# A change to a kernel

A Trainium2 kernel in raw Bass. Each change is traced through the code before it is run; then its result is given, and at the end why.

## The inputs

From the reference program:

~~~python
D_MODEL = 1024
BATCH = 1
SEQ = 512
DEPTH = 2
CHUNK = 64
N_MIXERS = 2
N_MLSTM = (DEPTH + 1) // 2
N_DIFF = DEPTH // 2
M_HEADS = 4
M_DK = D_MODEL // M_HEADS
M_DV = D_MODEL // M_HEADS
M_CONV = 4
M_IN_COLS = 2 * M_HEADS * M_DK + 2 * M_HEADS * M_DV + 2 * M_HEADS
D_HEADS = 8
D_HD = D_MODEL // (2 * D_HEADS)
D_VD = 2 * D_HD
D_IN_COLS = 3 * D_HEADS * D_VD
Q_BLOCK = 128
REL_BUCKETS = 32
REL_MAX_DIST = 128
D_FF = 2816
FFN_CONV = 3
LN_EPS = 1e-5
DEEPNORM_ALPHA = (2.0 * DEPTH) ** 0.25
DEEPNORM_BETA = (8.0 * DEPTH) ** -0.25
CTX_LEN = 256
GRID_W = 64
HEAD_DIM = 64
N_HEADS = D_MODEL // HEAD_DIM
CONV_CH = D_MODEL // 2
FOURIER_CH = D_MODEL // 2
FOURIER_GROUP = 64
CONV_WIDTH = 3
WIN_ROWS = 8
WIN_COLS = 16
D_FF_2 = 4 * D_MODEL
N_MOD = 6
EPS = 1e-6
_drawn_inputs = setup_inputs
def setup_inputs(seed=0):
    out = dict(first_inputs(seed))
    for name, value in second_inputs(seed + 1).items():
        if name != "x":
            out[name + "_2"] = value
    return out
def setup_inputs(seed=0):
    import zlib
    import numpy as np
    out = dict(_drawn_inputs(seed))
    spreads = {}
    factors = {'m_conv_b': 8.0,
     'm_norm_g': 8.0,
     'd_norm_g': 8.0,
     'f_conv_b': 5.436,
     'ctx_2': 24.464,
     'norm_mix_g_2': 5.683,
     'norm_mlp_g_2': 37.688,
     'na_q_g_2': 200.0,
     'na_k_g_2': 200.0,
     'na_rpb_2': 200.0,
     'c_ctx_2': 8.0,
     'na_w_qkv_2': 8.0,
     'na_w_out_2': 8.0}
    for name, (base, spread) in spreads.items():
        noise = np.random.default_rng([zlib.crc32(name.encode()), seed]).standard_normal(out[name].shape)
        drawn = base * np.exp(spread * noise) if base else spread * noise
        out[name] = __import__('jax').numpy.asarray(drawn.astype(out[name].dtype))
    for name, factor in factors.items():
        out[name] = (out[name] * factor).astype(out[name].dtype)
    return out
~~~

## The kernel

This version passes the check below. Parts that the changes do not touch are left out, as marked.

~~~python
from contextlib import ExitStack
import numpy as np
import concourse.bass as bass
from concourse import mybir
F32 = mybir.dt.float32
F32R = mybir.dt.float32r
ALU = mybir.AluOpType
ACT = mybir.ActivationFunctionType
AX = mybir.AxisListType.X
ds = bass.ds
P = 128
D = 1024
KT = D // P
T = 512
C = 256
TC = T + C
HALF_TC = TC // 2
# ... lines 18 to 22 left out
MH, DK = 4, 256
# ... lines 24 to 38 left out
def plan():
    phases, j0, kinds, adas = [], 0, {}, [16]
    def add(kind, n, layer, src, fill, nk=KT, ctx=False, ada=None, **more):
# ... lines 42 to 47 left out
        if ada is not None:
# ... lines 49 to 69 left out
    def mlp(layer, u_fill, h_fill, ctx, ada=None):
# ... lines 71 to 87 left out
    at, n = {}, 0
# ... lines 89 to 92 left out
        at[name] = (n, n + width)
# ... lines 94 to 105 left out
    def link(self, instruction):
        instruction.then_inc(self.semaphore, 1)
        self.count += 1
        self.engine.wait_ge(self.semaphore, self.offset + self.count)
# ... lines 110 to 115 left out
    if not (isinstance(value, int) and value <= 0):
        engine.wait_ge(semaphore, value)
def is_first(i):
    return isinstance(i, int) and i == 0
def rounds(engine, n, body, peel=False, steps=None, per=0):
    first = 0
    if peel:
        if steps:
            steps.enter(0, per)
        body(0)
        if steps:
            steps.leave(1)
        first = 1
    if n > first:
        with engine.Fori(first, n) as i:
            if steps:
                steps.enter(i - first if first else i, per)
            body(i)
            if steps:
                steps.leave(n - first)
def build(nc, a, out):
    with ExitStack() as stack:
        sem_made = {}
        def S(name):
            if name not in sem_made:
                sem_made[name] = stack.enter_context(nc.semaphore(name))
            return sem_made[name]
        KB = 1024
        base = (nc.sbuf_base + 511) // 512 * 512
        A_X = base
        A_CT = A_X + 16 * KB
# ... lines 147 to 153 stand in the diff
        A_C = A_T + 6 * KB
        def at(name, shape, offset, dtype=F32):
            return nc.alloc_sbuf_tensor_at(name, [P] + shape, dtype, offset=offset)
        XT = at("XT", [KT, T], A_X)
        CT = at("CT", [KT, C], A_CT)
        Hh = at("Hh", [KT, TC], A_B, F32R)
# ... lines 160 to 167 stand in the diff
        CSQ = at("CSQ", [C], A_U + 4 * KB)
        WH = at("WH", [4, KT, P], A_W, F32R)
        WL = at("WL", [4, KT, P], A_W + 16 * KB, F32R)
        RAW = at("RAW", [2, KT, P], A_RAW)
        ADA = at("ADA", [2, D], A_ADA)
        ADA0 = at("ADA0", [8, D], A_B + 16 * KB)
        RAW0 = [RAW[:, 0], RAW[:, 1]] + [ADA[:, u].rearrange("p (k n) -> p k n", k=KT) for u in range(2)]
        CB = at("CB", [2, D], A_CT)
        CB2 = at("CB2", [2, D], A_Y)
        AJ = at("AJ", [D], A_Y + 8 * KB)
        TT = at("TT", [2, TC], A_T)
        SB = [at("SB0", [TC], A_B + 21 * KB), at("SB1", [TC], A_B + 45 * KB)]
        UF = at("UF", [KT, TC], A_Y)
        SQ = at("SQ", [KT, T], A_U + 32 * KB)
        OH = at("OH", [KT, T], A_B, F32R)
        OL = at("OL", [KT, T], A_B + 16 * KB, F32R)
        o = A_C
        IDENT = at("IDENT", [P], o); o += 512
        MEAN = at("MEAN", [P], o); o += 512
        HALF = at("HALF", [P], o); o += 512
        TRI = at("TRI", [P], o); o += 512
        PRM = at("PRM", [NPRM], o); o += (4 * NPRM + 31) // 32 * 32
        MOD = at("MOD", [NADA, 2], o); o += 8 * NADA
        AD = at("AD", [4, 2], o); o += 32
        G2 = at("G2", [KT, 2], o); o += 64
        B2 = at("B2", [KT, 2], o); o += 64
        GATE = at("GATE", [KT, 2], o); o += 64
        COLS = at("COLS", [32], o); BSUM = at("BSUM", [2, 2], o); o += 128
        FLOOR = at("FLOOR", [16], o); o += 64
        SS = at("SS", [32], o); o += 128
        RSC = at("RSC", [32], o); BHL = at("BHL", [KT, 2, 2], o, F32R); o += 128
# ... lines 199 to 202 left out
        VX = at("VX", [4, MH, DK + 2], A_B + 32 * KB)
# ... lines 204 to 210 left out
        HN = at("HN", [4, D], A_U)
        WT = at("WT", [4, T], A_U + 40 * KB)
        PT = at("PT", [2, 4, T], A_U + 24 * KB)
        QD = at("QD", [16, T], A_B)
        VD = at("VD", [4, D], A_B + 32 * KB)
        STRIP = at("STRIP", [2, T], A_Y)
        DLAM = at("DLAM", [4 * DHD], A_Y + 4 * KB)
        DTMP = at("DTMP", [4 * DHD], A_Y + 5 * KB)
        PD = at("PD", [2, T], A_Y + 6 * KB)
        OD = at("OD", [2, 4, P], A_Y + 10 * KB)
        DSQ = at("DSQ", [P], A_Y + 14 * KB)
        ZD = at("ZD", [3, 2, T], A_U + 32 * KB)
        PTD = at("PTD", [2, T], A_U + 44 * KB)
        AXT = at("AXT", [TC], A_T)
        PRODW = T + C + 3
        APR = at("APR", [PRODW], A_Y + 12 * KB)
        ACV = at("ACV", [PRODW], A_Y + 16 * KB)
        FTT = at("FTT", [T // 2 + C // 2], A_Y)
        FP = at("FP", [TC], A_Y + 3 * KB)
        FG = at("FG", [6, 2 * P], A_Y + 6 * KB)
        YF = at("YF", [TC], A_Y + 20 * KB)
        FOD = at("FOD", [2, P], A_Y + 23 * KB)
        OH2 = at("OH2", [KT, TC], A_B, F32R)
        OL2 = at("OL2", [KT, TC], A_B + 24 * KB, F32R)
        DCS = at("DCS", [2 * P], A_ADA)
        DX = at("DX", [6, 2, P], A_ADA + KB)
        QN = at("QN", [KT, T], A_CT)
        QNl = at("QNl", [KT, T], A_CT, F32R)
        OHN = at("OHN", [KT, T], A_CT, F32R)
        VN = at("VN", [9, D], A_B + 8 * KB)
        KN = at("KN", [KT, TC], A_B + 44 * KB)
        KNl = at("KNl", [KT * TC + C], A_B + 44 * KB, F32R)
        OLN = at("OLN", [KT, TC], A_B + 44 * KB, F32R)
        NSQ = at("NSQ", [TC], A_B + 68 * KB)
        NRS = at("NRS", [2, TC], A_ADA)
        KNh = at("KNh", [2 * TC + C], A_T, F32R)
        QNh = at("QNh", [2, T], A_U, F32R)
        ZP = at("ZP", [3, 2, T], A_U + 4 * KB)
# ... lines 249 to 256 stand in the diff
        BANK += [stack.enter_context(nc.psum_tensor(f"bank{b}", [P, T], F32)) for b in range(4, 8)]
        def banks_of(p):
            if p["kind"] == "res" and p["layer"] == 1:
                return (0, 1, 2, 3)
            if p["layer"] == 3 and not p["ctx"] and p["kind"] != "na_v":
                return (0, 1, 2, 3)
            return (0, 1, 4, 7) if p["layer"] < 2 else (0, 1)
        FOURIER = ((BANK[4], BANK[5]), (BANK[6], BANK[7]))
        def turned_group(n, c):
            w = 2 * P if n else 4 * P
            return FOURIER[n][c][:, 0:w].rearrange("p (b q n) -> p b q n", q=2, n=64)
        def group_of(n, c):
            return FG[:, 4 * n:4 + 2 * n].rearrange("p b (q c n) -> p b q c n", q=2, c=2)[:, :, :, c]
        VT_BANKS = (((5, 6, 3, 0), (1, 4, 7, 2)), ((0, 1, 4, 5), (6, 7, 2, 3)))
        D_BACK = (2, 3, 2, 3, 2, 3, 4, 5)
        NA_S = ((6, 7), (0, 1))
        def nv_bank(engine, half, b):
            if b < 5:
                engine.wait_ge(S("nv_bank"), 5 * half + b + 1)
            else:
                engine.wait_ge(S("pe_job"), N_V + 4 * half + 4)
        def nv_tile(half, b):
            return VN[:, NA_VTILES.index(b * P) if b < 4 else 3 + b, half * T:(half + 1) * T]
        def two(ap):
            return ap.rearrange("p (a n) -> p a n", a=2)[:, :, 0:C]
        def na_keys(t, b):
            return slice(t * TC, t * TC + 2 * (C + NA_KEY0[b]))
        def bank_of(p, u):
            b = banks_of(p)
            return BANK[b[u % len(b)]]
        def pair_of(p, u):
            return PAIR[u % 2]
        def read_of(p, u):
            if p["ctx"]:
                return pair_of(p, u)[:, P:P + T], pair_of(p, u)[:, P + T:P + TC]
# ... lines 292 to 300 left out
        def brings_ada(p, i):
            return p["ada"] is not None and (p["ada"] not in ADA_GROUPS or p["groups"][0] <= i < p["groups"][1])
# ... lines 303 to 355 left out
        def _(sp):
# ... lines 357 to 388 left out
            for dst, name in ((IDENT, "ident"), (MEAN, "mean"), (HALF, "half"), (TRI, "tri")):
                sp.dma_start(dst[:], a[name]).then_inc(S("const_land"), 16)
            pending = None
            for n, p in enumerate(phases):
                def body(i, p=p, ada_before=None):
                    for u in range(4):
                        if not (p["j0"] == 0 and is_first(i)):
                            load_raw(i * 4 + (p["j0"] + u), u % 2)
                        if ada_before is not None:
# ... lines 398 to 408 left out
            if pending is not None:
# ... lines 410 to 429 left out
        def context_pool(pool, k, tiles):
            def gain(t):
                pool.wait_ge(S("c_mul"), 8 * k + t + 1)
                u = UF[:, t, T:TC]
                pool.tensor_scalar(u, u, G2[:, t, 1:2], B2[:, t, 1:2], ALU.mult, ALU.add).then_inc(S("c_normed"), 1)
# ... lines 435 to 441 left out
        def normed_low(pool, fill):
            for t in range(KT):
                pool.wait_ge(S("uf_done"), 8 * fill + t + 1)
                pool.tensor_tensor(U1l[:, t], UF[:, t, 0:T], U1h[:, t].bitcast(F32), ALU.subtract).then_inc(S("u_ready"), 1)
        @block.gpsimd
        def _(pool):
            def lo(j, s4, s2):
                pool.wait_ge(S("hi_done"), j + 1)
                pool.tensor_tensor(WL[:, s4], RAW[:, s2], WH[:, s4].bitcast(F32), ALU.subtract)\
# ... lines 451 to 479 left out
            def neighbourhood_pool():
                def low(t):
                    pool.wait_ge(S("n_hi"), t + 1)
                    pool.tensor_tensor(QNl[:, t], QN[:, t], QNh[:, t % 2].bitcast(F32), ALU.subtract)
                    pool.tensor_tensor(KNl[:, t * TC:(t + 1) * TC], KN[:, t], KNh[:, t % 2 * TC:(t % 2 + 1) * TC].bitcast(F32),
                                       ALU.subtract).then_inc(S("n_lo"), 1)
                def out_low(t):
                    pool.wait_ge(S("o_hi"), 16 + t + 1)
                    pool.tensor_tensor(OLN[:, t, 0:T], OF[:, t % 2], OHN[:, t].bitcast(F32), ALU.subtract).then_inc(S("o_ready"), 1)
                pool.wait_ge(S("pe_job"), N_V + 5)
                pool.memset(NB[:, 0:C], 0.0).then_inc(S("n_zero"), 1)
                low(0)
                low(1)
                for t in range(KT):
                    if t + 2 < KT:
                        low(t + 2)
                    out_low(t)
            before = None
            for n, p in enumerate(phases):
# ... lines 499 to 508 left out
                idx = ends_in_ln(before) if before is not None else None
                if idx is not None and idx != 3:
# ... lines 511 to 527 left out
                behind_ln = idx is not None and idx != 3
# ... lines 529 to 550 left out
        def ffn_lo(dve, tile, pair, half):
            dve.wait_ge(S("h_hi"), pair + 1)
            dve.tensor_tensor(flat(Hl[:, ds(tile, 1), 0:T]), TA2[:, half], flat(Hh[:, ds(tile, 1), 0:T]).bitcast(F32),
                              ALU.subtract).then_inc(S("h_ready"), 1)
# ... lines 555 to 575 left out
        def load_bias(act, t):
            o = C * (1 + t % 2 * 6)
            act.dma_start(NB[:, o:o + 6 * C], a["nbias"][t]).then_inc(S(f"nb_land{t % 2}"), 16)
# ... lines 579 to 633 left out
        def neighbourhood_act(act):
# ... lines 635 to 647 left out
            for i in range(NA_N):
# ... lines 649 to 654 left out
                act.activation(flat(PTN[:, i % 2]), JUNK[:], ACT.Copy).then_inc(S("n_pt"), 1)
# ... lines 656 to 663 left out
        def after_act(act, p, ln_act, rms_act, steps):
            what = norm_after(p)
            is_last = p is phases[-1]
            if what is None:
# ... lines 668 to 675 left out
        def _(act):
# ... lines 677 to 681 left out
            def diff_act(residual):
# ... lines 683 to 687 left out
                def copy_job(j, dst, scale=1.0):
                    act.wait_ge(S("pe_job"), j + 1)
                    act.activation(dst, BANK[j % 2][:], ACT.Copy, scale=scale).then_inc(S("bank_read"), 1)
# ... lines 691 to 756 left out
            def opening_tile(t):
                act.wait_ge(S(f"ada_begin{(2 * t + 1) % 8}"), 32 * (t // 4 + 1))
                act.wait_ge(S("g2_done"), t + 1)
                act.activation(U1h[:, t], XT[:, t], ACT.Identity, bias=B2[:, t, 0:1], scale=G2[:, t, 0:1]).then_inc(S("u_hi"), 1)
                act.activation(UF[:, t, 0:T], XT[:, t], ACT.Identity, bias=B2[:, t, 0:1], scale=G2[:, t, 0:1])\
# ... lines 762 to 779 left out
            def ln_act(p, idx):
# ... lines 781 to 787 left out
                for t in range(KT):
# ... lines 789 to 792 left out
                    else:
                        act.activation(U1h[:, t], XT[:, t], ACT.Identity, bias=B2[:, t, 0:1], scale=G2[:, t, 0:1])\
                            .then_inc(S("u_hi"), 1)
                        act.activation(UF[:, t, 0:T], XT[:, t], ACT.Identity, bias=B2[:, t, 0:1], scale=G2[:, t, 0:1])\
                            .then_inc(S("uf_done"), 1)
            def context_hi(k, t):
                act.wait_ge(S("c_normed"), 8 * k + t + 1)
                act.activation(Uh[:, t, T:TC], UF[:, t, T:TC], ACT.Copy).then_inc(S("uc_hi"), 1)
            def rms_act(k, p, ctx):
# ... lines 802 to 810 left out
                for t in range(KT):
# ... lines 812 to 816 left out
                    act.activation(Uh[:, t, 0:T], UF[:, t, 0:T], ACT.Identity, bias=B2[:, t, 0:1]).then_inc(S("u_hi"), 1)
# ... lines 818 to 835 left out
            def epilogue(i, p, u):
                bank_out(i, p, u)
                if ends_in_ln(p) is not None:
                    shifted_squares(ends_in_ln(p), i, u)
            def bank_out(i, p, u):
# ... lines 841 to 855 left out
                elif kind == "vt":
                    if u == 3:
# ... lines 858 to 860 left out
                        for b in range(4):
                            src, dst = BANK[VT_BANKS[p["layer"]][i][b]][:], VD[:, b, i * T:(i + 1) * T]
                            if p["layer"] == 0:
                                src, dst = src.rearrange("p (h n) -> p h n", h=2), VX[:, b, 2 * i:2 * i + 2, 0:DK]
                            act.activation(dst, src, ACT.Copy).then_inc(S("bank_read"), 1)
# ... lines 866 to 877 left out
                elif kind == "mlp_up":
# ... lines 879 to 882 left out
                    ins = act.activation(TT[:, u % 2, 0:T], SB[u][:, 0:T] if early else bank[:], ACT.Relu,
                                         bias=BSUM[:, u, 0:1] if early else 0.0)
                    if p["ctx"]:
                        ins = act.activation(TT[:, u % 2, T:TC], SB[u][:, T:TC] if early else cbank, ACT.Relu,
                                             bias=BSUM[:, u, 1:2] if early else 0.0)
# ... lines 888 to 893 left out
                elif kind == "res2" or (kind == "down" and p["last"] and p["layer"] == 2):
# ... lines 895 to 906 left out
                    ins = act.activation(token_view(k, Uh[:, jl, 0:T]), input_view(k, XT[:, jl]), ACT.Copy, scale=G2[:, jl, 0:1])
                    if k == 1:
                        ins = act.activation(Uh[:, jl, T:TC], CT[:, jl], ACT.Copy, scale=G2[:, jl, 1:2])
# ... lines 910 to 939 left out
                elif kind in ("na_q", "na_k"):
# ... lines 941 to 943 left out
                    if kind == "na_q" and is_first(i) and u < early_jobs(p):
                        act.wait_ge(S("early_done"), 3)
                        ins = act.activation(QN[:, u], bank[:], ACT.Identity, bias=BSUM[:, u, 0:1])
# ... lines 947 to 954 left out
            for n, p in enumerate(phases):
# ... lines 956 to 970 left out
                if first(p, "ab", 2):
                    for dst, name in ((DCS, "dcs"), (DX, "dx")):
                        act.dma_start(dst[:], a[name]).then_inc(S("table_land"), 16)
# ... lines 974 to 1025 left out
                if p is phases[-1]:
                    rounds(act, n_rounds - 1, body)
                    body(n_rounds - 1)
                elif p["kind"] in ("vt", "na_v") or norm_after(p) is not None and not first(p, "res", 1):
# ... lines 1030 to 1105 left out
        def values_pe(pe, p):
            for j in range(8):
# ... lines 1108 to 1114 left out
                for kk in range(2):
# ... lines 1116 to 1118 left out
                    for b in range(4):
                        for w in (WH, WL):
                            pe.matmul(BANK[banks[b]][:], U1h[:, k, b * P:(b + 1) * P], flat(w[:, i, 4 * kk:4 * kk + 4]),
                                      start=k == 0 and w is WH, stop=False)
# ... lines 1123 to 1266 left out
        def na_values_pe(pe, p, head_norm):
            for j in range(8):
                half, i = divmod(j, 4)
                pe.wait_ge(S("lo_done"), N_V + j + 1)
                for g, (kk, b) in enumerate([(kk, b) for kk in range(2) for b in ((0, 2, 5, 4, 1, 3) if j else (0, 1, 5, 4, 2, 3))]
# ... lines 1272 to 1287 left out
                    for m, (x, w) in enumerate(((Uh, WH), (Ul, WH), (Uh, WL))):
# ... lines 1289 to 1293 left out
        def neighbourhood_pe(pe):
# ... lines 1295 to 1304 left out
            def av(i):
# ... lines 1306 to 1316 left out
                for s, tile in enumerate((7, 8, v0, v1)):
                    for c in range(2):
                        mm = pe.matmul(BANK[4][64 * c:64 * c + 64, b * P:(b + 1) * P],
                                       VN[:, tile, (2 * t + c) * NHD:(2 * t + c + 1) * NHD],
                                       PTN[:, i % 2, c, s * P:(s + 1) * P], start=s == 0, stop=s == 3)
# ... lines 1322 to 1343 left out
        def _(pe):
# ... lines 1345 to 1396 left out
            def halves(p, u):
                if p["ctx"]:
                    return pair_of(p, u)[:, P:T], pair_of(p, u)[:, T:T + HALF_TC]
                return bank_of(p, u)[:], None
            def side_by_side(p):
                xh, xl = (U1h, U1l) if p["layer"] < 2 else (Uh, Ul)
# ... lines 1403 to 1406 left out
                w0 = HALF_TC if p["ctx"] else T
                def first_half(k):
                    pe.wait_ge(S("u_hi"), p["fill"] + k + 1)
                    for u in jobs:
                        for w in (WH, WL):
                            pe.matmul(halves(p, u)[0], w[:, u, k], xh[:, k, 0:w0], start=k == 0 and w is WH, stop=False)
                    pe.wait_ge(S("u_ready"), p["fill"] + k + 1)
                    for u in jobs:
                        mm = pe.matmul(halves(p, u)[0], WH[:, u, k], xl[:, k, 0:w0], start=False, stop=k == KT - 1)
                        if k == KT - 1 and not p["ctx"]:
                            mm.then_inc(S("pe_job"), 1)
                def second_half(k, us):
                    pe.wait_ge(S("uc_ready"), p["fill"] - 32 + k + 1)
                    for u in us:
                        for m, (w, x) in enumerate(((WH, xh), (WH, xl), (WL, xh))):
                            mm = pe.matmul(halves(p, u)[1], w[:, u, k], x[:, k, HALF_TC:TC], start=k == 0 and m == 0,
# ... lines 1423 to 1441 left out
            def products(p, u, k):
                xh, xl = {"u": (U1h, U1l) if p["layer"] < 2 else (Uh, Ul), "h": (Hh, Hl),
                          "o": {2: (OH2, OL2), 3: (OHN, OLN)}.get(p["layer"], (OH, OL))}[p["src"]]
                st, en = k == inner(p)[0], k == inner(p)[-1]
                for m, (w, x) in enumerate(((WH, xh), (WH, xl), (WL, xh))):
                    if p["ctx"]:
                        for dst, c in zip(halves(p, u), (0, HALF_TC)):
                            mm = pe.matmul(dst, w[:, u, k], x[:, k, c:c + HALF_TC], start=st and m == 0, stop=en and m == 2)
                    else:
                        mm = pe.matmul(bank_of(p, u)[:], w[:, u, k], x[:, k, 0:T], start=st and m == 0, stop=en and m == 2)
# ... lines 1452 to 1472 left out
            def stream(i, p):
# ... lines 1474 to 1483 left out
                for u in range(begun, 4):
# ... lines 1485 to 1489 left out
                    for k in inner(p):
                        if k == 5 and p["kind"] == "na_k" and not (u == 0 and is_first(i)):
                            head_norm_pe(i, p, u - 1)
                        if begun and idx is not None and k == 2 and u == 2 and LN_SHIFT[idx] == 1:
# ... lines 1494 to 1497 left out
                        if k == inner(p)[-1] and idx is not None and 4 * i + u == 7:
                            ln_sums(idx)
                        elif k == inner(p)[-1] and norm_after(p) is not None and 4 * i + u == 7:
# ... lines 1501 to 1509 left out
                    if idx is not None and 4 * i + u == LN_SHIFT[idx]:
# ... lines 1511 to 1562 left out
                widen(BANK[7], 60, 2, "ctx_wide")
            def products_for_the_clock(n):
                for _ in range(n):
                    pe.matmul(BANK[6][:, 0:P], MEAN[:], IDENT[:], start=True, stop=True)
            def ln_sums(idx):
                by_token, rest = (BANK[b] for b in LN_BANKS[idx][2:])
                pe.wait_ge(S("z_seven"), idx + 1)
                token_sums(BANK[1], ZS[:, 0:T], True, False)
                pe.wait_ge(S("sq_add"), 6 * idx + 6)
                token_sums(by_token, SQ[:, 0], True, False)
                pe.matmul(rest[:], MEAN[:], ZS[:, 0:T], start=True, stop=False)
                if idx == 3:
                    pe.wait_ge(S("dve_squares"), 1)
                    context_sums(BANK[3], CSQ[:], True, True).then_inc(S("cs_sum"), 1)
            def ln_pe(idx):
                by_token, rest = (BANK[b] for b in LN_BANKS[idx][2:])
                products_for_the_clock(4)
                pe.wait_ge(S("shifted"), 8 * idx + 8)
                token_sums(BANK[1], XT[:, 7], False, True).then_inc(S("d_sum"), 1)
                pe.wait_ge(S("squared"), 8 * idx + 8)
                token_sums(by_token, SQ[:, 7], False, True).then_inc(S("var_sum"), 1)
                pe.matmul(rest[:], MEAN[:], XT[:, 7], start=False, stop=True).then_inc(S("mean_sum"), 1)
                widen_tokens(idx + 1)
                products_for_the_clock(7)
            def rms_sums(k, ctx):
                pe.wait_ge(S("x_sum"), 8 * k - 1)
                token_sums(BANK[5], TT[:, 0, 0:T], True, False)
                if ctx:
                    pe.wait_ge(S("c_sum"), 8 * k - 1)
                    context_sums(BANK[7], TT[:, 0, T:TC], True, False)
            def early_tile(k, p, u, t):
                pe.wait_ge(S("gained"), 8 * (k - 1) + t + 1)
# ... lines 1595 to 1613 stand in the diff
                    for t in tiles:
                        if t == 0:
                            pe.wait_ge(S("lo_done"), p["j0"] + u + 1)
                            pe.wait_ge(S("bank_read"), p["j0"] - 1 + u if p["ctx"] else p["j0"] - 3)
                        early_tile(k, p, u, t)
                def last_sums():
                    pe.wait_ge(S("x_sq"), 8 * k)
                    token_sums(BANK[5], TT[:, 1, 0:T], False, True).then_inc(S("ms_sum"), 1)
                    if ctx:
                        pe.wait_ge(S("c_sq"), 8 * k)
                        context_sums(BANK[7], TT[:, 1, T:TC], False, True).then_inc(S("cs_sum"), 1)
                if early_jobs(p) == 2:
                    begin(0, range(2))
                    last_sums()
                    begin(1, range(1))
                    widen_tokens(5 + k)
                    begin(1, range(1, 2))
                    widen_context(k)
                    for t in range(2, 6):
# ... lines 1633 to 1641 stand in the diff
                    begin(0, range(3, 5))
                    widen_tokens(5 + k)
                    begin(0, range(5, 6))
# ... lines 1645 to 1651 stand in the diff
                    pe.wait_ge(S("const_land"), 16 * 4)
                if first(p, "res", 0):
                    mlstm_pe(pe)
                if p["kind"] == "vt":
                    values_pe(pe, p)
                    continue
                if p["kind"] == "qkd":
                    diff_pe(pe)
                    continue
                if p["kind"] == "na_v":
                    na_values_pe(pe, p, head_norm_pe)
                    continue
                if first(p, "res2", 3):
                    neighbourhood_pe(pe)
                if p["j0"] == 0:
                    rounds(pe, p["n"] // 4 - 1, lambda i, p=p: stream(i + 1, p))
                elif p["kind"] == "gate_o":
                    stream(0, p)
                    pe.wait_ge(S("bank_read"), 24)
                    pe.wait_ge(S("gate_rows"), 1)
                    for q in range(2):
                        for b in range(4):
                            mm = pe.transpose(BANK[2][:, 16 * q + 4 * b:16 * q + 4 * b + 4], GM[0:4, 1 + q, b * P:(b + 1) * P],
                                              IDENT[0:4, 0:4])
                    mm.then_inc(S("gate_cols_pe"), 1)
                    pe.wait_ge(S("table_land"), 16)
                    mlstm_gates_pe(pe, 0)
                    stream(1, p)
                elif first(p, "res", 1):
                    stream(1, p)
                elif first(p, "res", 0):
                    mixer_output(p)
                    stream(1, p)
                elif norm_after(p) is not None:
# ... lines 1686 to 1693 left out
                if what and what[0] == "ln":
                    ln_pe(what[1])
                    if what[1] == 3 and p is not phases[-1]:
# ... lines 1697 to 1713 left out
                elif what and p is not phases[-1]:
                    rms_pe(what[1], what[2], phases[n + 1])
        @block.vector
        def _(dve):
# ... lines 1718 to 1743 left out
            def ln_gains(layer, vec, idx):
# ... lines 1745 to 1747 left out
                link(dve.tensor_tensor(B2[:, :, 0:1], G2[:, :, 1:2], b, ALU.mult))
                link(dve.tensor_tensor(B2[:, :, 0:1], B2[:, :, 0:1], mod(layer, vec), ALU.add))
                link(dve.tensor_tensor(G2[:, :, 0:1], G2[:, :, 1:2], g, ALU.mult))
            def rms_gains(layer, vec, idx):
# ... lines 1752 to 1758 left out
                link(dve.tensor_copy(B2[:, :, 0:n], mod(layer, vec, 0, n)))
            dve.wait_ge(S("prm_land"), 16)
            dve.wait_ge(S("cb_ready"), 1)
            def opening_lo(t):
                dve.wait_ge(S("uf_done"), t + 1)
                dve.tensor_tensor(U1l[:, t], UF[:, t, 0:T], U1h[:, t].bitcast(F32), ALU.subtract).then_inc(S("u_ready"), 1)
            def opening_sums(k):
# ... lines 1766 to 1773 left out
                dve.tensor_tensor(B2[:, k, 0:1], AD[:, q, 0:1], prm("bada", 2 * k), ALU.add)
                dve.scalar_tensor_tensor(out=G2[:, k, 0:1], in0=AD[:, q + 1, 0:1], scalar=1.0, in1=prm("bada", 2 * (KT + k)),
                                         op0=ALU.add, op1=ALU.add).then_inc(S("g2_done"), 1)
            def opening_weight_lo(j):
                dve.wait_ge(S("hi_done"), j + 1)
                dve.tensor_tensor(WL[:, j], RAW0[j], WH[:, j].bitcast(F32), ALU.subtract).then_inc(S("lo_done"), 1)
# ... lines 1780 to 1791 left out
            dve.tensor_tensor(GWl[:], GW[:], GWh[:].bitcast(F32), ALU.subtract).then_inc(S("gate_lo"), 1)
# ... lines 1793 to 1802 left out
            def gate_rows_dve():
# ... lines 1804 to 1811 left out
                link(dve.tensor_tensor(GR[0:4, 6], GR[0:4, 4], GR[0:4, 3], ALU.subtract))
                link(dve.tensor_tensor_scan(GR[0:4, 7], GR[0:4, 6], GR[0:4, 6], 0.0, ALU.add, ALU.bypass))
                link(dve.tensor_tensor(GM[0:4, 1], GR[0:4, 0], GR[0:4, 7], ALU.subtract))
# ... lines 1815 to 1818 left out
            def conv(dst, bank, taps, weight, bias, begun=False):
                if not begun:
                    link(dve.tensor_scalar(dst, bank[:], weight(taps - 1), bias, ALU.mult, ALU.add))
                for back in range(1, taps):
                    ins = dve.scalar_tensor_tensor(out=dst[:, back:T], in0=bank[:, 0:T - back], scalar=weight(taps - 1 - back),
                                                   in1=dst[:, back:T], op0=ALU.mult, op1=ALU.add)
# ... lines 1825 to 1878 left out
            def residual(i, p, u, bank, cbank):
                jl, j = i * 4 + u, i * 4 + (p["j0"] + u)
                idx = ends_in_ln(p)
                if idx is not None and (idx, jl) != (0, 7):
# ... lines 1883 to 1891 left out
                if idx is not None and jl == 7:
# ... lines 1893 to 1913 left out
            def epilogue(i, p, u):
# ... lines 1915 to 1938 left out
                elif kind == "mlp_up":
# ... lines 1940 to 1942 left out
                    ins = dve.scalar_tensor_tensor(out=TT[:, u % 2, 0:T], in0=SB[u][:, 0:T] if early else bank[:],
                                                   scalar=BSUM[:, u, 0:1] if early else 0.0, in1=TT[:, u % 2, 0:T], op0=op, op1=ALU.mult)
                    if p["ctx"]:
                        ins = dve.scalar_tensor_tensor(out=TT[:, u % 2, T:TC], in0=SB[u][:, T:TC] if early else cbank,
                                                       scalar=BSUM[:, u, 1:2] if early else 0.0, in1=TT[:, u % 2, T:TC], op0=op, op1=ALU.mult)
                    ins.then_inc(S("early_done" if early else "bank_read"), 1)
                    dve.wait_ge(S("h_hi2"), jj + 1)
                    dve.tensor_tensor(flat(Hl[:, ds(jl, 1), 0:w]), TT[:, u % 2, 0:w], flat(Hh[:, ds(jl, 1), 0:w]).bitcast(F32),
                                      ALU.subtract).then_inc(S("h_ready"), 1)
# ... lines 1952 to 1959 left out
                elif kind == "ab":
                    if u == 0:
                        dve.wait_ge(S("f_copy"), i + 1)
                        at_least(dve, S("f_first"), 2 * i)
                        for out, x, upper in ((FP[:, 0:T], bank[:, 0:T // 2], FTT[:, 0:T // 2]),
# ... lines 1965 to 1968 left out
                            for q, op in enumerate((ALU.add, ALU.subtract)):
# ... lines 1970 to 1979 left out
                    elif u == 2:
# ... lines 1981 to 1994 left out
                        for q, op in enumerate((ALU.add, ALU.subtract)):
# ... lines 1996 to 1998 left out
                        dve.tensor_tensor(flat(OL2[:, ds(4 + i, 1)]), YF[:], flat(OH2[:, ds(4 + i, 1)]).bitcast(F32), ALU.subtract)\
                            .then_inc(S("o_ready"), 1)
                    elif u == 3:
# ... lines 2002 to 2006 left out
                        link(dve.tensor_tensor(flat(OL2[:, ds(i, 1), 0:T]), ACV[:, 1:1 + T],
                                               flat(OH2[:, ds(i, 1), 0:T]).bitcast(F32), ALU.subtract))
                        link(dve.tensor_tensor(flat(OL2[:, ds(i, 1), T:TC]), ACV[:, T + 2:T + 2 + C],
                                               flat(OH2[:, ds(i, 1), T:TC]).bitcast(F32), ALU.subtract))
# ... lines 2011 to 2037 left out
            def na_logits(i):
# ... lines 2039 to 2046 left out
                for c in range(2):
                    o = 2 * C * (1 + t % 2 * 6 + 3 * c + NA_MASK[b])
                    m = 2 * (i % 3) + c
                    dve.tensor_tensor_reduce(two(ZP[:, i % 3, c]), two(BANK[NA_S[i % 2][c]][:]), two(NB[:, 0:o]), -1.0, 3.0e38,
# ... lines 2051 to 2063 left out
            def ln(p, idx, nxt):
# ... lines 2065 to 2073 left out
                link(dve.tensor_tensor(SM[:, 48:52], one_of_each(by_token), SM[:, 44:48], ALU.subtract))
                dve.tensor_scalar(SM[:, 48:52], SM[:, 48:52], 0.0, None, ALU.max).then_inc(S("var_ready"), 1)
                def centre(t):
                    dve.tensor_tensor(XT[:, t], XT[:, t], rest[:], ALU.subtract).then_inc(S("centred"), 1)
                dve.wait_ge(S("token_root"), idx + 1)
                dve.reciprocal(SM[:, 56:60], SM[:, 48:52]).then_inc(S("token_scale"), 1)
                dve.wait_ge(S("mean_sum"), 2 * idx + 2)
                centre(0)
                dve.wait_ge(S("scale_wide"), idx + 1)
                for t in range(KT):
                    dve.wait_ge(S("centred"), 8 * idx + t + 1)
                    dve.tensor_tensor(XT[:, t], XT[:, t], BANK[2][:], ALU.mult).then_inc(S("normed"), 1)
                    for n in (1, 2) if t == 0 else (t + 2,):
                        if n < KT:
                            centre(n)
                if idx == 3:
                    dve.wait_ge(S("mean_sum"), 9)
                    dve.tensor_copy(SQ[:, 1], BANK[1][:]).then_inc(S("var_ready"), 1)
            def token_scale(n, ctx=False):
                dve.wait_ge(S("token_root"), n)
                dve.reciprocal(SM[:, 56:60], SM[:, 48:52]).then_inc(S("token_scale"), 1)
                if ctx:
                    dve.wait_ge(S("ctx_root"), n - 4)
                    dve.reciprocal(SM[:, 60:62], SM[:, 52:54]).then_inc(S("ctx_scale"), 1)
                dve.wait_ge(S("scale_wide"), n)
            RMS_OF = ((2, 0, 0), (2, 3, 2), (3, 0, 1), (3, 3, 3))
            def gained_low(p, jl):
                k = norm_after(p)[1]
                dve.wait_ge(S("gained_hi"), 8 * (k - 1) + jl + 1)
                u = token_view(k, Uh[:, jl, 0:T]).bitcast(F32)
                ins = dve.scalar_tensor_tensor(out=token_view(k, Ul[:, jl, 0:T]), in0=input_view(k, XT[:, jl]), scalar=G2[:, jl, 0:1],
                                               in1=u, op0=ALU.mult, op1=ALU.subtract)
                if k == 1:
                    ins = dve.scalar_tensor_tensor(out=Ul[:, jl, T:TC], in0=CT[:, jl], scalar=G2[:, jl, 1:2],
                                                   in1=Uh[:, jl, T:TC].bitcast(F32), op0=ALU.mult, op1=ALU.subtract)
                ins.then_inc(S("gained"), 1)
# ... lines 2110 to 2117 stand in the diff
                ins = dve.tensor_tensor(SB[u][:, 0:T], bank[:], TT[:, 0, 0:T], ALU.mult)
                if p["ctx"]:
                    dve.wait_ge(S("ctx_out"), k + 1)
                    ins = dve.tensor_tensor(SB[u][:, T:TC], cbank, TT[:, 1, 0:C], ALU.mult)
                ins.then_inc(S("bank_read"), 1)
            def rms(k, p, ctx):
                def low(t):
                    dve.wait_ge(S("u_hi"), 8 * (4 + k) + t + 1)
                    dve.scalar_tensor_tensor(out=Ul[:, t, 0:T], in0=UF[:, t, 0:T], scalar=B2[:, t, 0:1],
                                             in1=Uh[:, t, 0:T].bitcast(F32), op0=ALU.add, op1=ALU.subtract).then_inc(S("u_ready"), 1)
                def context_low(t):
                    dve.wait_ge(S("uc_hi"), 8 * k + t + 1)
                    dve.tensor_tensor(Ul[:, t, T:TC], UF[:, t, T:TC], Uh[:, t, T:TC].bitcast(F32), ALU.subtract)\
                        .then_inc(S("uc_ready"), 1)
                behind = 2 if k else 3
                if k == 0:
                    rms_gains(*RMS_OF[k])
                token_scale(5 + k, ctx)
                if k:
                    dve.sem_inc(S("x_sum"), 1)
                    if ctx:
                        dve.sem_inc(S("c_sum"), 1)
                for t in range(KT):
                    if k == 0:
                        dve.wait_ge(S("x_done"), 8 * 3 + t + 1)
                    u, x, scale = UF[:, t, 0:T], XT[:, t], BANK[4][:]
                    if k == 2:
                        u = u.rearrange("p (w r) -> p r w", r=ROWS)
                        x, scale = (v.rearrange("p (r w) -> p r w", r=ROWS) for v in (x, scale))
                    dve.scalar_tensor_tensor(out=u, in0=x, scalar=G2[:, t, 0:1], in1=scale, op0=ALU.mult, op1=ALU.mult)\
                        .then_inc(S("rms_normed"), 1)
                    if t >= 1:
                        low(t - 1)
# ... lines 2151 to 2158 left out
                low(KT - 1)
# ... lines 2160 to 2164 left out
            def mlstm_dve():
# ... lines 2166 to 2177 left out
                def mixed_lo(t):
                    dve.wait_ge(S("o_hi"), t + 1)
                    dve.tensor_tensor(OL[:, t], OS[:, t], OH[:, t].bitcast(F32), ALU.subtract).then_inc(S("o_ready"), 1)
                for h in range(MH):
                    dve.wait_ge(S("m_mb"), h + 1)
                    for s in range(4):
                        dve.tensor_scalar(WT[:, s, 0:T - P * s], BANK[6 + h % 2][:, P * s:T], COLS[:, 4 * s + h:4 * s + h + 1], 0.0,
                                          ALU.subtract, ALU.max).then_inc(S("m_arg"), 1)
# ... lines 2186 to 2206 left out
            def diff_dve():
# ... lines 2208 to 2211 left out
                dve.tensor_reduce(SM[:, 0:2], DTMP[:, 0:128].rearrange("p (q n) -> p q n", q=2), AX, ALU.add).then_inc(S("lam_sums"), 1)
                link(dve.tensor_scalar(SM[:, 32:40], PRM[:, COL["dnorm_g"][0]:COL["dnorm_g"][1]], 1.0 - LAMBDA_INIT, None, ALU.mult))
                def lambda_of():
                    dve.wait_ge(S("lam_exp"), 1)
                    link(dve.tensor_tensor(SM[:, 4:5], SM[:, 3:4], SM[:, 2:3], ALU.subtract))
# ... lines 2217 to 2256 left out
                def head_lo(h):
                    dve.wait_ge(S("o_hi"), 8 + h + 1)
                    dve.tensor_tensor(OL[:, h], TT[:, h % 2, 0:T], OH[:, h].bitcast(F32), ALU.subtract).then_inc(S("o_ready"), 1)
# ... lines 2260 to 2293 left out
                na_logits(1)
                for i in range(NA_N):
                    t, b = divmod(i, 4)
                    if i + 2 < NA_N:
                        na_logits(i + 2)
                    if b == 0 and t >= 1:
                        out_of(t - 1)
                    if b == 2 and t + 2 < KT:
                        head_hi(t + 2)
                    if b == 3:
                        roots(t)
                out_of(KT - 1)
            for n, p in enumerate(phases):
                if first(p, "res", 0):
                    mlstm_dve()
                if p["kind"] == "qkd":
                    diff_dve()
                    continue
                if first(p, "vt", 0):
                    gate_rows_dve()
                if p["kind"] == "na_k":
                    link(dve.tensor_scalar(SM[:, 40:41], prm("qg"), NHD ** -0.5, None, ALU.mult))
                if first(p, "ab", 2):
                    dve.wait_ge(S("uc_ready"), 8)
                    link(dve.memset(APR[:], 0.0))
                if first(p, "res2", 3):
                    neighbourhood_dve()
                if p["j0"] and p["kind"] in ("qk", "up", "mlp_up", "down", "res", "res2"):
                    dve.wait_ge(S("bank_read"), p["j0"])
                if "gates" in p:
                    before_res(p)
                if norm_after(p) is not None and ends_in_ln(p) is None:
# ... lines 2326 to 2333 stand in the diff
                        behind = p["kind"] == "qk"
                        if first(p, "res", 0) and (i, u) == (1, 3):
                            before_tile(0, 7)
                        if brings_ada(p, i) and not behind:
                            ada_job(i - p["groups"][0], p["ada"], u)
                        epilogue(i, p, u)
                        if brings_ada(p, i) and behind:
                            ada_job(i - p["groups"][0], p["ada"], u)
                    if brings_ada(p, i):
                        ada_out(i - p["groups"][0], p["ada"])
                if p["ada"] in (96, 144):
                    dve.wait_ge(S("cb_ready"), 3 if p["ada"] == 96 else 5)
                if p["kind"] == "gate_o":
                    body(0)
                    dve.wait_ge(S("gate_cols_pe"), 1)
                    dve.tensor_copy(COLS[:], BANK[2][:, 0:32]).then_inc(S("gate_cols"), 1)
                    body(1)
                    continue
                if p["kind"] == "na_v":
                    body(0)
                    body(1)
                    continue
                if norm_after(p) is not None or p["ada"] in ADA_GROUPS or p["kind"] == "ab":
                    for i in range(p["n"] // 4):
                        body(i)
                else:
                    rounds(dve, p["n"] // 4, body, peel=peeled(p) or p["kind"] == "up" or early_jobs(p) > 0, steps=steps, per=links(p))
                if p["kind"] == "up":
                    pair = (p["seen"] + p["n"]) // 2 - 1
                    ffn_prod(dve, pair, 1)
                    ffn_lo(dve, p["n"] // 2 - 1, pair, 1)
                what = norm_after(p)
                is_last = p is phases[-1]
# ... lines 2367 to 2383 left out
def wide_jobs(w):
    halves = w.reshape(KT // 2, 2, P, 2, T).transpose(3, 0, 2, 1, 4)
    return halves.reshape(KT, P, KT, P)
# ... lines 2387 to 2391 left out
def layout(i):
# ... lines 2393 to 2398 left out
    st = [jobs(m_in[:, :2 * D], every, range(16)), wide_jobs(m_in[:, 2 * D:3 * D]),
          jobs(m_in[:, 3 * D:4 * D], every, range(KT)), jobs(i["m_w_out"][0], every, range(KT))]
    def ffn(l):
        for g in range(3):
            tiles = list(range(8 * g, min(8 * g + 8, FT)))
            st.append(jobs(i["f_w_up"][l], every, [c for t in tiles for c in (t, FT + t)]))
            st.append(jobs(i["f_w_down"][l], tiles, range(KT)))
    def mlp(l):
        for g in range(MLP_GROUPS):
            st.append(jobs(i["mlp_w1_2"][l], every, range(8 * g, 8 * g + 8)))
            st.append(jobs(i["mlp_w2_2"][l], list(range(8 * g, 8 * g + 8)), range(KT)))
    ffn(0)
    d_in = i["d_w_in"][0]
    st += [wide_jobs(d_in[:, 2 * D:]), jobs(d_in, every, [c for h in range(DH) for c in (h, DH + h)]),
           jobs(i["d_w_out"][0], every, range(KT))]
    ffn(1)
    st += [jobs(i["ab_w_in_2"][0], every, [c for t in range(4) for c in (12 + t, t, 4 + t, 8 + t)]),
           jobs(i["ab_w_out_2"][0], every, range(KT))]
    mlp(0)
    st += [jobs(i["na_w_qkv_2"][0], every, range(16)), wide_jobs(i["na_w_qkv_2"][0][:, 2 * D:]),
           jobs(i["na_w_out_2"][0], every, range(KT))]
    mlp(1)
    a["wst"] = np.concatenate(st)
# ... lines 2422 to 2495 left out
~~~

## The check

Each version is built for the chip and then run in the instruction-level simulator with its race detector on. The run must end, and the outputs must be finite and agree with the reference within bounds. A version can fail by a data race, a semaphore race, a deadlock, NaN or inf, wrong values, a read of memory that it has not written, or a refusal by the build. The simulator fills memory that was never written with NaN and refuses most reads of bytes that still belong to an earlier tile.

## Change 1, to the kernel above

~~~diff
--- before.py
+++ after.py
@@ -147,7 +147,7 @@
         A_B = A_CT + 8 * KB
         A_Y = A_B + 48 * KB
         A_U = A_Y + 24 * KB
-        A_W = A_U + 48 * KB
+        A_W = A_U + 48 * KB + 128
         A_RAW = A_W + 32 * KB
         A_ADA = A_RAW + 8 * KB
         A_T = A_ADA + 8 * KB
@@ -160,8 +160,9 @@
         Hl = at("Hl", [KT, TC], A_B + 24 * KB, F32R)
         TG = at("TG", [2, T], A_Y + 16 * KB)
         TA2 = at("TA2", [2, T], A_Y + 20 * KB)
-        Uh = at("Uh", [KT, TC], A_U, F32R)
-        Ul = at("Ul", [KT, TC], A_U + 24 * KB, F32R)
+        UB = at("UB", [KT, TC + 4], A_U, F32R)
+        Uh = UB[:, :, 0:TC]
+        Ul = at("Ul", [KT, TC], A_U + 24 * KB + 128, F32R)
         U1h = at("U1h", [KT, T], A_U, F32R)
         U1l = at("U1l", [KT, T], A_U + 16 * KB, F32R)
         ZS = at("ZS", [TC], A_U)
@@ -249,8 +250,8 @@
         OF = at("OF", [2, T], A_U + 16 * KB)
         RB = at("RB", [8, 64], A_U + 20 * KB)
         RX = at("RX", [T], A_U + 22 * KB)
-        NB = at("NB", [24 * 256], A_U + 24 * KB)
-        PTN = at("PTN", [2, 2, T], A_U + 37 * KB)
+        NB = at("NB", [24 * 256], A_U + 24 * KB + 128)
+        PTN = at("PTN", [2, 2, T], A_U + 37 * KB + 128)
         PAIR = [stack.enter_context(nc.psum_tensor(f"pair{b}", [P, 2 * T], F32)) for b in range(2)]
         JUNK = PAIR[1]
         BANK = [PAIR[b // 2][:, b % 2 * T:(b % 2 + 1) * T] for b in range(4)]
@@ -1595,19 +1596,21 @@
                 for m, (w, x) in enumerate(((WH, Uh), (WH, Ul), (WL, Uh))):
                     st, en = t == 0 and m == 0, t == KT - 1 and m == 2
                     if p["ctx"]:
-                        for dst, c in zip(halves(p, u), (0, HALF_TC)):
-                            mm = pe.matmul(dst, w[:, u, t], x[:, t, c:c + HALF_TC], start=st, stop=en)
+                        pe.matmul(halves(p, u)[0], w[:, u, t], x[:, t, 0:HALF_TC], start=st, stop=en)
+                        if x is Uh:
+                            mm = pe.matmul(pair_of(p, u)[:, T:T + HALF_TC + 4], w[:, u, t], UB[:, t, HALF_TC:TC + 4], start=st, stop=en)
+                        else:
+                            mm = pe.matmul(halves(p, u)[1], w[:, u, t], x[:, t, HALF_TC:TC], start=st, stop=en)
                     else:
                         mm = pe.matmul(bank_of(p, u)[:], w[:, u, t], x[:, t, 0:T], start=st, stop=en)
                 if t == KT - 1:
                     mm.then_inc(S("pe_job"), 1)
                 elif u == early_jobs(p) - 1:
                     mm.then_inc(S("gained_used"), 1)
-            def shift_sums(p, u):
-                n = 4 if p["ctx"] else 2
+            def shift_sums(u):
                 for t in range(KT):
                     for w in (WH, WL):
-                        pe.matmul(BANK[5 + u][:, 0:n], w[:, u, t], BHL[:, t].rearrange("p a b -> p (a b)")[:, 0:n],
+                        pe.matmul(BANK[5 + u][:, 0:2], w[:, u, t], BHL[:, t].rearrange("p a b -> p (a b)")[:, 0:2],
                                   start=t == 0 and w is WH, stop=t == KT - 1 and w is WL)
             def rms_pe(k, ctx, p):
                 def begin(u, tiles):
@@ -1633,9 +1636,8 @@
                         for u in range(2):
                             early_tile(k, p, u, t)
                     for u in range(2):
-                        early_tile(k, p, u, KT - 2)
-                        shift_sums(p, u)
-                        early_tile(k, p, u, KT - 1)
+                        for t in (KT - 2, KT - 1):
+                            early_tile(k, p, u, t)
                 else:
                     begin(0, range(3))
                     last_sums()
@@ -1645,7 +1647,7 @@
                     if ctx:
                         widen_context(k)
                     begin(0, range(6, KT - 1))
-                    shift_sums(p, 0)
+                    shift_sums(0)
                     begin(0, range(KT - 1, KT))
             for n, p in enumerate(phases):
                 if first(p, "vt", 0):
@@ -2110,8 +2112,8 @@
             def early_scaled(k, p, u):
                 dve.wait_ge(S("pe_job"), p["j0"] + u + 1)
                 bank, cbank = read_of(p, u)
-                link(dve.tensor_reduce(BSUM[:, u, 0:2 if p["ctx"] else 1],
-                                       BANK[5 + u][:, 0:4 if p["ctx"] else 2].rearrange("p (w h) -> p w h", h=2), AX, ALU.add))
+                shifts = pair_of(p, u)[:, T + HALF_TC:T + HALF_TC + 4] if p["ctx"] else BANK[5 + u][:, 0:2]
+                link(dve.tensor_reduce(BSUM[:, u, 0:2 if p["ctx"] else 1], shifts.rearrange("p (w h) -> p w h", h=2), AX, ALU.add))
                 if k == 2:
                     dve.tensor_tensor(by_column(bank[:]), by_column(bank[:]), in_grid(TT[:, 0, 0:T]), ALU.mult).then_inc(S("early_done"), 1)
                     return
@@ -2326,8 +2328,9 @@
                     if p is not phases[-1]:
                         k = norm_after(p)[1]
                         rms_gains(*RMS_OF[k])
-                        link(dve.tensor_copy(BHL[:, :, :, 0], B2[:]))
-                        link(dve.tensor_tensor(BHL[:, :, :, 1], B2[:], BHL[:, :, :, 0].bitcast(F32), ALU.subtract))
+                        high, low = ((UB[:, :, TC + h:TC + 4:2] if k == 1 else BHL[:, :, :, h]) for h in range(2))
+                        link(dve.tensor_copy(high, B2[:]))
+                        link(dve.tensor_tensor(low, B2[:], high.bitcast(F32), ALU.subtract))
                     link(dve.memset(TT[:, 0], 0.0))
                 def body(i, p=p):
                     for u in range(4):
~~~

### Trace

**Step 1. The hunks.**
- Layout: `A_W` moves up 128 bytes, and with it `A_RAW`, `A_ADA`, `A_T` and `A_C`.
- `Uh` becomes the view `UB[:, :, 0:TC]` of a tensor with pitch TC + 4. `Ul` starts 128 bytes higher.
- `NB` and `PTN` move 128 bytes higher.
- `early_tile`: for ctx, the second-half matmul with `Uh` is 388 columns wide and includes `UB[:, t, TC:TC+4]`.
- `shift_sums(u)` handles 2 columns only. It is gone from the two-job branch.
- `early_scaled` takes shifts from pair columns 896:900 for ctx, else from `BANK[5+u][:, 0:2]`.
- DVE gains: high and low shifts go to `UB` when k == 1, else to `BHL`.

**Step 2. Bytes of the U region.** TC = 768 and the pitch is 772, so one tile is 3088 bytes. Eight tiles are 24704 = 24·1024 + 128. `Ul` starts exactly there and takes 24576, ending at 48 KiB + 128, where `A_W` now starts. The 128-byte growth is small; NPRM is not printed, so the total cannot be formed. All new starts are legal for 4-byte elements.

**Step 3. Does the new pitch make an aliased buffer meet a tile that is still being read?** In layer 3 the values jobs release tiles in rising order: `wide_jobs` cuts K into pairs, and the pool writes `NB[:, 0:C]` after `pe_job` N_V + 5.
- `NB` and `PTN` moved by the same 128 as `Ul`, so each covers the same `Ul` tiles as before. `NB` starts at 24704, just where `Uh` ends. The part of `NB` in use is 13·256·4 = 13 KiB, ending at 37 KiB + 128, the start of `PTN`.
- `QNh` at 0..4096 meets tiles 0 (0..3072) and 1 (3088..6160), as before.
- `ZP` slot 0 (4096..8192) meets tiles 1 and 2; slot 1 (8192..12288) meets 2 and 3; slot 2 (12288..16384) meets the tail of 3 (up to 12336), 4 and 5. Tile 3 is new there, but a wait that frees tile 5 has freed tile 3.
- `OF[1]` (18432..20480) newly meets tile 5's tail up to 18512, and still meets tile 6. `RB` meets 6 and 7; `RX` meets 7.

Tiles only moved upwards, so `QNh`, `ZP`, `OF`, `RB` and `RX`, which lie within `Uh`, can newly meet only an earlier released tile. The waits in the left-out lines need not grow.

**Step 4. The unmoved `SQ` (32..48 KiB) against `Ul`.** `SQ` serves the LN phases of layers 0 and 1, where U1h and U1l are the operands. At idx 3, `SQ[:, 1]` (34..36 KiB) receives a copy. `Ul` tile 2 now ends at 33.125 KiB, short of it; tile 3 covers it as before. The tail of tile 3 enters `SQ[:, 2]`, whose reads precede `var_sum`, hence precede the roots and the RMS pass. `ZS` (0..3072) stops just before tile 0's extra columns; `CSQ` (4..5 KiB) misses tile 1's at 6160. No conflict.

**Step 5. Who writes the four extra columns?** For k = 1, `UB[:, :, TC + h:TC + 4:2]` selects 768 and 770 for h = 0, 769 and 771 for h = 1, each [P, 8, 2], the shape of `B2[:]`. `link(dve.tensor_copy(high, B2[:]))` completes before the subtraction reads `high.bitcast(F32)`, and the subtraction is linked too. The bitcast keeps the element size, so step 2 is harmless. Both are ordinary SBUF operands with partitions from dim 0. The number of linked instructions is unchanged, so `self.count` stays aligned.

**Step 6. Is PE's read ordered behind that write?** `early_tile` waits for `gained` at 8·0 + t + 1. DVE increments `gained` in `gained_low`, in the epilogues after both links. For t = 0, value 1 already implies the columns are complete; the same holds for t = 3 and t = 7. As for earlier owners, the ab phase's products read only `x[:, k, c:c+HALF_TC]`, ending at 768, so they never touch the extras, and ACT writes `Uh` only to TC. Layer 1's users of these bytes are several phases back.

**Step 7. The matmul.** `UB[:, t, 384:772]` is 388 columns. The destination is pair columns 512..900, within the second bank (512..1024), and under the 512-column limit. Trip t = 0, m = 0 has start set and covers 388 columns; m = 1 adds the low activations over 384, without start; m = 2 adds WL·Uh over 388. At t = 7, m = 2 has stop and covers all 388. The Trainium skill's PSUM page says that a matmul without the first flag adds where bits are set: here m = 0 set them for all 388, and m = 1 leaves 896..900 alone. The first half is in the other bank, so its start clears nothing here. `x is Uh` compares the same Python object and is true for m = 0 and 2. `mm` is the last matmul and carries `pe_job`.

**Step 8. Are the values the same?** Columns 896..900 hold (WH + WL) times hi and lo for the main stream, then hi and lo for the context. `rearrange("p (w h) -> p w h", h=2)` sums hi with lo, giving two values for `BSUM[:, u, 0:2]`. That is what the four-column `shift_sums` formed. `read_of` scales only 128..640 and 640..896, so shifts are not multiplied by the token scale.

**Step 9. Bank reuse.** `early_scaled` waits for `pe_job` j0 + u + 1. PE is then on the other pair (u = 1 uses PAIR[1]) and returns to PAIR[0] for u = 2 under `bank_read`, which increments after the linked reduction. Before the first write, `bank_read` ≥ j0 − 1 for u = 0 frees PAIR[0], and ≥ j0 for u = 1 frees PAIR[1]. The reduction has one PSUM input.

**Step 10. The other branches.** Could a ctx phase come with k other than 1? The context's gained writes exist only under `if k == 1`, and the two-job branch calls `widen_context(k)` unconditionally. The one-job branch calls `shift_sums(0)`, reading `BHL` w = 0, written for k = 2 and 3 before `gained`. `BANK[5][:, 0:2]` gives one sum for one BSUM column. `early_jobs` itself is left out; the k = 2 consumer uses only `BSUM[:, u, 0:1]`, which agrees with no ctx. The removed `shift_sums` carried no wait or increment.

**Step 11. Other users of `Uh`.** The printed ones index `Uh[:, t, a:b]`, which works on the view. Left-out uses cannot be checked.

**Step 12. Weighing.** No fault was found. The riskiest new access is PE's read of `UB[:, t, TC:TC+4]`, closed by the two `link(...)` lines ahead of the `gained` increments, with `pe.wait_ge(S("gained"), 8 * (k - 1) + t + 1)` on the reading side. The remaining risk is in hidden code: the exact space total and the ctx flag of k = 2 and 3. The forecast is a pass.

Verdict before the run: it passes the check (chance of passing: 88 in 100).

### Result

The version passed the check.

## Why change 1 passed

A near version read memory that it had not written, or went out of bounds:

~~~text
RuntimeError: Attempt to read data for sbuf tensor UB_55 (id: 12) accessed memory that's potentially conflicting with
  - NB_143 (line 156, 
~~~

From that version to this one:

~~~diff
--- before.py
+++ after.py
@@ -251,6 +251,6 @@
         RB = at("RB", [8, 64], A_U + 20 * KB)
         RX = at("RX", [T], A_U + 22 * KB)
-        NB = at("NB", [24 * 256], A_U + 24 * KB)
-        PTN = at("PTN", [2, 2, T], A_U + 37 * KB)
+        NB = at("NB", [24 * 256], A_U + 24 * KB + 128)
+        PTN = at("PTN", [2, 2, T], A_U + 37 * KB + 128)
         PAIR = [stack.enter_context(nc.psum_tensor(f"pair{b}", [P, 2 * T], F32)) for b in range(2)]
         JUNK = PAIR[1]
~~~

The easiest break is the seam between the widened `Uh` storage and `NB`. The pitch TC + 4 = 772 makes a tile 3088 bytes, so `UB` ends at 24704, 128 bytes past 24 KiB. Tile 7 covers 21616 to 24704.

In the near version `NB` still began at `A_U + 24 * KB` = 24576. Its first 128 bytes were then columns 740 to 771 of `UB` tile 7: 28 activation columns and the four shift columns. The pool runs `pool.wait_ge(S("pe_job"), N_V + 5)` and then `pool.memset(NB[:, 0:C], 0.0)`. The code's `wide_jobs` gives each values job two K tiles, so five jobs have finished half 1 with tiles 0 and 1 only. The last job of that half still has to read tile 7.

The message names a read of `UB_55` against `NB_143`. The exact instructions are likely this memset and a values matmul, since the text is cut off.

`NB = at("NB", [24 * 256], A_U + 24 * KB + 128)` starts at the end of `UB` and on `Ul` tile 0, which that wait has released. The rule, from the message, is that the simulator refuses most reads made through one tensor of bytes now owned by a conflicting tensor. `PTN` moves along because the used 13 KiB of `NB` now end at 37 KiB + 128.

The new shift columns are also ordered, by the linked writes before `gained`.

On a chip. No chip run of this version is shown, and a pass in the simulator leaves that open.

The trace in hindsight. The forecast was right. Step 3 decided it: it noted that `NB` starts at 24704 "just where `Uh` ends" and still covers the same `Ul` tiles, with the wait at N_V + 5. It did not spell out that the old start would have put the memset on `UB` tile 7, and step 12 ranked the read of the four new columns as riskier than this seam. The result settles, for the simulator, the space total, the unseen uses of `Uh` and the unseen ctx flags of k = 2 and 3, which steps 2, 10 and 11 left open. Step 3's release order for `QNh`, `ZP`, `OF`, `RB` and `RX`, and step 9's return to PAIR[0], rested partly on left-out waits.

To carry over. When the row pitch of a tensor in a hand-placed region grows, recompute its end in bytes and find every alias that began at the old end. Then move that alias past the new end, or check that the wait before its first write also covers the last tile of the grown tensor.
